# A change to a kernel

A Trainium2 kernel in Tile for eight cores. Each change is traced through the code before it is run; then its result is given, and at the end why.

## The reference

~~~python
import jax, jax.numpy as jnp
from jax import lax
import numpy as np
D_MODEL = 2048
BATCH = 1
SEQ = 256
DEPTH = 2
N_MIXERS = 2
N_HEADS = 16
HEAD_DIM = D_MODEL // N_HEADS
ATTN_WIDTH = N_HEADS * HEAD_DIM
MOBA_BLOCK = 256
MOBA_TOPK = 3
Q_CHUNK = 8
ROPE_THETA = 10000.0
CONV_WIDTH = D_MODEL
CONV_K = 31
RMS_EPS = 1e-6
LN_EPS = 1e-5
NEG = -1e30
N_ATTN_LAYERS = (DEPTH + 1) // 2
N_CONV_LAYERS = DEPTH // 2
kernel_name = "hybrid_moba_conformer_sandwich"
def rms_norm(x, g):
    xf = x.astype(jnp.float32)
    y = xf * lax.rsqrt(jnp.mean(xf * xf, axis=-1, keepdims=True) + RMS_EPS)
    return (y * g.astype(jnp.float32)).astype(x.dtype)
def layer_norm(x, g, b):
    xf = x.astype(jnp.float32)
    mu = jnp.mean(xf, axis=-1, keepdims=True)
    var = jnp.mean(jnp.square(xf - mu), axis=-1, keepdims=True)
    y = (xf - mu) * lax.rsqrt(var + LN_EPS)
    return (y * g.astype(jnp.float32) + b.astype(jnp.float32)).astype(x.dtype)
def apply_rope(t):
    s, d = t.shape[2], t.shape[3]
    half = d // 2
    inv_freq = 1.0 / (ROPE_THETA ** (jnp.arange(half, dtype=jnp.float32) * 2.0 / d))
    ang = jnp.arange(s, dtype=jnp.float32)[:, None] * inv_freq[None, :]
    cos, sin = jnp.cos(ang), jnp.sin(ang)
    tf = t.astype(jnp.float32)
    t1, t2 = tf[..., :half], tf[..., half:]
    return jnp.concatenate([t1 * cos - t2 * sin, t2 * cos + t1 * sin], axis=-1).astype(t.dtype)
def moba_attention(q, k, v):
    b, h, s, d = q.shape
    nb = -(-s // MOBA_BLOCK)
    pad = nb * MOBA_BLOCK - s
    kp = jnp.pad(k, ((0, 0), (0, 0), (0, pad), (0, 0)))
    vp = jnp.pad(v, ((0, 0), (0, 0), (0, pad), (0, 0)))
    k_blk = kp.reshape(b, h, nb, MOBA_BLOCK, d)
    v_blk = vp.reshape(b, h, nb, MOBA_BLOCK, d)
    k_mean = jnp.mean(k_blk.astype(jnp.float32), axis=3)
    scale = d ** -0.5
    q_blk = jnp.arange(s) // MOBA_BLOCK
    gate = jnp.einsum('bhsd,bhnd->bhsn', q.astype(jnp.float32), k_mean)
    past = jnp.arange(nb)[None, :] < q_blk[:, None]
    gate = jnp.where(past, gate, NEG)
    kk = min(MOBA_TOPK, nb)
    _, sel = lax.top_k(gate, kk)
    sel_valid = sel < q_blk[:, None]
    b_idx = jnp.arange(b)[:, None, None, None]
    h_idx = jnp.arange(h)[None, :, None, None]
    n_chunks = s // Q_CHUNK
    def chunk(c):
        start = c * Q_CHUNK
        qc = lax.dynamic_slice_in_dim(q, start, Q_CHUNK, axis=2)
        selc = lax.dynamic_slice_in_dim(sel, start, Q_CHUNK, axis=2)
        validc = lax.dynamic_slice_in_dim(sel_valid, start, Q_CHUNK, axis=2)
        j = start // MOBA_BLOCK
        k_own = lax.dynamic_index_in_dim(k_blk, j, axis=2, keepdims=False)
        v_own = lax.dynamic_index_in_dim(v_blk, j, axis=2, keepdims=False)
        k_sel = k_blk[b_idx, h_idx, selc]
        v_sel = v_blk[b_idx, h_idx, selc]
        s_own = jnp.einsum('bhqd,bhkd->bhqk', qc, k_own).astype(jnp.float32) * scale
        s_sel = jnp.einsum('bhqd,bhqnkd->bhqnk', qc, k_sel).astype(jnp.float32) * scale
        qpos = start + jnp.arange(Q_CHUNK)
        kpos = j * MOBA_BLOCK + jnp.arange(MOBA_BLOCK)
        s_own = jnp.where(kpos[None, :] <= qpos[:, None], s_own, NEG)
        s_sel = jnp.where(validc[..., None], s_sel, NEG)
        scores = jnp.concatenate(
            [s_own, s_sel.reshape(b, h, Q_CHUNK, kk * MOBA_BLOCK)], axis=-1)
        p = jax.nn.softmax(scores, axis=-1).astype(v.dtype)
        p_own = p[..., :MOBA_BLOCK]
        p_sel = p[..., MOBA_BLOCK:].reshape(b, h, Q_CHUNK, kk, MOBA_BLOCK)
        return (jnp.einsum('bhqk,bhkd->bhqd', p_own, v_own)
                + jnp.einsum('bhqnk,bhqnkd->bhqd', p_sel, v_sel))
    outs = lax.map(chunk, jnp.arange(n_chunks))
    return outs.transpose(1, 2, 0, 3, 4).reshape(b, h, s, d)
def moba_mixer(hn, w_in, w_out):
    b, s, _ = hn.shape
    proj = hn @ w_in
    q, k, v, z = jnp.split(proj, 4, axis=-1)
    to_heads = lambda t: t.reshape(b, s, N_HEADS, HEAD_DIM).transpose(0, 2, 1, 3)
    q, k, v = apply_rope(to_heads(q)), apply_rope(to_heads(k)), to_heads(v)
    o = moba_attention(q, k, v).transpose(0, 2, 1, 3).reshape(b, s, ATTN_WIDTH)
    return (o * jax.nn.silu(z)) @ w_out
def conformer_mixer(hn, w_in, b_in, w_dw, b_dw, ln_g, ln_b, w_out, b_out):
    proj = hn @ w_in
    ab = proj[..., :2 * CONV_WIDTH] + b_in
    z = proj[..., 2 * CONV_WIDTH:]
    a, g = jnp.split(ab, 2, axis=-1)
    u = a * jax.nn.sigmoid(g)
    u = lax.conv_general_dilated(
        u, w_dw[:, None, :].astype(u.dtype), window_strides=(1,),
        padding=((CONV_K - 1, 0),), dimension_numbers=('NWC', 'WIO', 'NWC'),
        feature_group_count=CONV_WIDTH) + b_dw
    u = jax.nn.silu(layer_norm(u, ln_g, ln_b))
    return (u * jax.nn.silu(z)) @ w_out + b_out
def setup_float32(seed: int = 0) -> dict:
    key = jax.random.key(0)
    ks = jax.random.split(key, 16)
    f32 = jnp.float32
    nrm = lambda k, shape, scale: jax.random.normal(k, shape, f32) * scale
    return {
        "x": nrm(ks[0], (BATCH, SEQ, D_MODEL), 1.0),
        "pre_norm_g": 1.0 + nrm(ks[1], (DEPTH, D_MODEL), 0.05),
        "post_norm_g": 1.0 + nrm(ks[2], (DEPTH, D_MODEL), 0.05),
        "attn_w_in": nrm(ks[3], (N_ATTN_LAYERS, D_MODEL, 4 * ATTN_WIDTH), D_MODEL ** -0.5),
        "attn_w_out": nrm(ks[4], (N_ATTN_LAYERS, ATTN_WIDTH, D_MODEL), ATTN_WIDTH ** -0.5),
        "conv_w_in": nrm(ks[5], (N_CONV_LAYERS, D_MODEL, 3 * CONV_WIDTH), D_MODEL ** -0.5),
        "conv_b_in": nrm(ks[6], (N_CONV_LAYERS, 2 * CONV_WIDTH), 0.02),
        "conv_w_dw": nrm(ks[7], (N_CONV_LAYERS, CONV_K, CONV_WIDTH), CONV_K ** -0.5),
        "conv_b_dw": nrm(ks[8], (N_CONV_LAYERS, CONV_WIDTH), 0.02),
        "conv_ln_g": 1.0 + nrm(ks[9], (N_CONV_LAYERS, CONV_WIDTH), 0.05),
        "conv_ln_b": nrm(ks[10], (N_CONV_LAYERS, CONV_WIDTH), 0.02),
        "conv_w_out": nrm(ks[11], (N_CONV_LAYERS, CONV_WIDTH, D_MODEL), CONV_WIDTH ** -0.5),
        "conv_b_out": nrm(ks[12], (N_CONV_LAYERS, D_MODEL), 0.02),
    }
def reference_float32(x, pre_norm_g, post_norm_g, attn_w_in, attn_w_out, conv_w_in, conv_b_in,
              conv_w_dw, conv_b_dw, conv_ln_g, conv_ln_b, conv_w_out, conv_b_out):
    for i in range(DEPTH):
        hn = rms_norm(x, pre_norm_g[i])
        li = i // N_MIXERS
        if i % N_MIXERS == 0:
            y = moba_mixer(hn, attn_w_in[li], attn_w_out[li])
        else:
            y = conformer_mixer(hn, conv_w_in[li], conv_b_in[li], conv_w_dw[li], conv_b_dw[li],
                                conv_ln_g[li], conv_ln_b[li], conv_w_out[li], conv_b_out[li])
        x = x + rms_norm(y, post_norm_g[i])
    return x
_drawn_inputs = setup_float32
def setup_float32(seed=0):
    import zlib
    import numpy as np
    out = dict(_drawn_inputs(seed))
    spreads = {}
    factors = {'conv_b_in': 4.332, 'conv_ln_b': 4.847}
    for name, (base, spread) in spreads.items():
        noise = np.random.default_rng([zlib.crc32(name.encode()), seed]).standard_normal(out[name].shape)
        drawn = base * np.exp(spread * noise) if base else spread * noise
        out[name] = __import__('jax').numpy.asarray(drawn.astype(out[name].dtype))
    for name, factor in factors.items():
        out[name] = (out[name] * factor).astype(out[name].dtype)
    return out
def setup_inputs():
    return {k: jnp.asarray(v).astype(jnp.bfloat16) for k, v in setup_float32(0).items()}
def reference(**inputs):
    out = reference_float32(**{k: v.astype(jnp.float32) for k, v in inputs.items()})
    return jax.tree.map(lambda v: v.astype(jnp.bfloat16), out)
~~~

## The kernel

This version passes the check below. Parts that the changes do not touch are left out, as marked.

~~~python
import math
import ml_dtypes
import numpy as np
import concourse.bass as bass
from concourse import mybir
BF = mybir.dt.bfloat16
F32 = mybir.dt.float32
I32 = mybir.dt.int32
ET = mybir.EngineType
ACTF = mybir.ActivationFunctionType
ALU = mybir.AluOpType
AX = mybir.AxisListType
ALLC = ("core_a", "core_b", "hbm")
def input_shard_spec():
    return {
        "attn_w_out": (None, ALLC, None),
        "conv_w_dw": (None, None, ALLC),
        "conv_b_dw": (None, ALLC),
        "conv_w_out": (None, None, ALLC),
        "conv_b_out": (None, ALLC),
    }
def _tables():
    p = np.arange(128)
    ident = np.eye(128)
    mask = np.where(p[None, :] > p[:, None], -1e30, 0.0)
    perm = np.zeros((128, 128))
    perm[(p + 64) % 128, p] = 1.0
    m32 = 0.5 * (p[:, None] % 32 == np.arange(32)[None, :])
    inv = 1.0 / (10000.0 ** (np.arange(64) * 2.0 / 128.0))
    ang = np.arange(256)[None, :] * inv[:, None]
    cos = np.concatenate([np.cos(ang), np.cos(ang)], 0)
    sin = np.concatenate([-np.sin(ang), np.sin(ang)], 0)
    b = np.concatenate([ident, mask, perm, m32, cos, sin], 1).astype(ml_dtypes.bfloat16)
    f = ident.astype(np.float32)
    return b, f
class _Engine:
    def __init__(self, log, name):
        self._log, self._name = log, name
    def __getattr__(self, op):
        return lambda *a, **k: self._log.append((self._name, op, a, k))
class _Program:
    def __init__(self):
        self.log = []
        for e in ("tensor", "vector", "scalar", "gpsimd", "sync"):
            setattr(self, e, _Engine(self.log, e))
    def groups(self):
        out, key, size = [], None, 0
        for i, (e, op, a, k) in enumerate(self.log):
            w = 1
            if e == "tensor":
                n = a[0].free_size() if callable(a[0].free_size) else a[0].free_size
                new = (e, a[0].tensor.name, n >= 128)
                w = 4 if n >= 128 else 1
            else:
                new = i
            if out and new == key and size + w <= 16:
                out[-1].append(i)
                size += w
            else:
                out.append([i])
                key, size = new, w
        return out
ORDER = [
    18, 12, 0, 1, 2, 14, 3, 13, 7, 5, 19, 6, 4, 8, 20, 10, 21, 9, 33, 11, 24, 22, 27, 23, 25, 28, 34, 29, 44, 30,
    26, 48, 45, 15, 49, 31, 17, 47, 16, 50, 37, 53, 38, 54, 32, 39, 35, 46, 43, 36, 55, 57, 41, 80, 40, 56, 42,
    81, 51, 82, 52, 83, 61, 85, 62, 65, 63, 58, 59, 66, 60, 72, 74, 67, 75, 64, 76, 73, 77, 68, 78, 69, 86, 79,
    70, 88, 89, 84, 71, 90, 91, 87, 92, -6, 117, 118, 120, 119, 121, 93, 122, 94, 124, 132, 95, 96, 127, 123, 97,
    98, 125, 99, 128, 100, 126, 129, 135, 136, 101, 133, 130, 131, 102, 137, 138, 134, 106, 103, 139, 104, -8,
    140, 107, 105, 141, 108, 109, 142, 144, -1, 110, 143, 145, 111, 112, 146, 147, -3, 157, 113, 158, 192, 114,
    153, 148, 115, 154, 116, 149, 155, 181, 156, 161, 150, 162, 169, 163, 182, 170, 151, 164, 184, 183, 159, 152,
    171, 193, 172, 173, 194, 231, 185, 174, 232, 201, 202, 203, 233, 204, 186, 195, 187, 205, 160, 165, 175, 166,
    188, 167, 176, 168, 177, 234, 178, 211, 189, 212, 179, 235, 190, 238, 180, 191, 239, 206, 207, 208, 209, 213,
    240, 210, 241, 246, 247, 248, 256, 249, 214, 215, 257, 216, 217, 218, 219, 236, 227, 259, 237, 258, 242, 228,
    260, 243, 250, 244, 261, 251, 245, 220, 221, 222, 252, 223, 224, 225, 253, 226, 196, 254, 229, 197, 255, 198,
    230, 199, 262, 200, 263, 354, 294, 295, 265, 296, 297, 355, 264, 289, 290, 291, 292, 298, 356, 299, 268, 357,
    269, 270, 266, 300, 271, 274, 301, 293, 302, 272, 267, 303, 273, 307, 308, 309, 310, 311, 312, 313, 314, 275,
    315, 316, 317, 318, 323, 319, 320, 276, 321, 322, 304, 279, 325, 305, 277, 280, 324, 306, 326, 281, 278, 327,
    330, 283, 328, 282, 331, 284, 329, 286, 285, 332, 287, -8, 334, 333, 288, 339, 335, -4, 358, 336, 337, 359,
    338, 360, 340, 341, 361, 342, 344, 362, 343, 346, 347, 363, 348, 351, 345, 349, 364, 365, 350, 352, 366, 353,
    367, 368, -17, 371, 369, 372, 370, 373, 374, 375, 376, 378, 377, 379, 380, 381, 382, 383,
]
def kernel(tc, ins, outs):
    nc = real = tc.nc
    G = [list(range(8))]
    tb, tf = _tables()
    tabb = nc.inline_tensor(tb, name="tabb")
    tabf = nc.inline_tensor(tf, name="tabf")
    out = outs[0]
    x = ins["x"]
    w0 = ins["attn_w_in"][0].rearrange("(k p) n -> p k n", p=128)
    wo0 = ins["attn_w_out"][0].rearrange("(k p) n -> p k n", p=128)
    w1 = ins["conv_w_in"][0].rearrange("(k p) n -> p k n", p=128)
    wo1 = ins["conv_w_out"][0].rearrange("(k p) n -> p k n", p=128)
    scale = 128.0 ** -0.5
    pid = nc.sync.partition_id()
    pida = nc.scalar.partition_id()
    pidp = nc.gpsimd.partition_id()
    with tc.sbuf_pool(name="sb", bufs=1) as sb, tc.psum_pool(name="ps", bufs=1) as pp:
        def T(shape, name, dt=BF, tag=None):
            return sb.tile(shape, dt, name=name, tag=tag or name)
        banks = {t: pp.tile([128, 512], F32, name=t, tag=t) for t in ("m0", "m1", "t0", "t1", "a0", "a1", "a2", "a3")}
        def P(shape, tag, name, dt=F32, at=0):
            n = int(np.prod(shape[1:]))
            ap = banks[tag][:] if dt == F32 else banks[tag][:].bitcast(dt)
            ap = ap[0:shape[0], at:at + n]
            if len(shape) == 3:
                ap = ap.rearrange("p (a b) -> p a b", a=shape[1])
            return ap
        xin = T([128, 2, 2048], "xin")
        xo = T([32, 2048], "xo")
        cbi = T([128, 128], "cbi")
        cb = T([128, 800], "cb")
        identf = T([128, 128], "identf", F32)
        vs = T([50, 128], "vs")
        vs2 = T([8, 128], "vs2")
        W0 = T([128, 16, 4, 256], "W0")
        WO0 = T([128, 2, 2048], "WO0")
        W1 = T([128, 16, 3, 256], "W1")
        WO1 = T([128, 16, 256], "WO1")
        Aq = T([8, 4, 256], "Aq")
        RY = [[T([128, 8, 128], f"RY{h}{c}") for c in range(2)] for h in range(2)]
        XA = [T([128, 8, 256], f"XA{h}") for h in range(2)]
        r2all = [T([128, 8, 16], f"r2all{h}", F32) for h in range(2)]
        RX1 = [T([128, 8, 32], f"RX1{h}") for h in range(2)]
        lnall = [T([8, 256], f"lnall{h}", F32) for h in range(2)]
        UZ = [[T([128, 8, 128], f"UZ{h}{c}") for c in range(2)] for h in range(2)]
        vrow = T([128, 2, 256], "vrow")
        fall = [T([128, 8, 1], f"fall{h}", F32) for h in range(2)]
        fin = [T([128, 8, 256], f"fin{h}") for h in range(2)]
        ident = cbi[:]
        maskU = cb[:, 0:128]
        perm = cb[:, 128:256]
        m32 = cb[:, 256:288]
        cosT = cb[:, 288:544]
        sinT = cb[:, 544:800]
        with tc.manual_schedule(engines={ET.PE, ET.Activation, ET.DVE, ET.Pool, ET.SP}):
            xv = x[0].rearrange("(t p) c -> p t c", p=128)
            kp = lambda ap: ap.rearrange("(k p) -> k p", p=128)
            def ldw0(i, c, n):
                nc.sync.dma_start(
                    out=W0[:, n * c:n * c + n, i, :], in_=w0[:, n * c:n * c + n, bass.ds(pid * 256 + 2048 * i, 256)])
            w1dma = []
            def ldw1(i, c):
                d = real.sync.dma_start(
                    out=W1[:, 4 * c:4 * c + 4, i, :], in_=w1[:, 4 * c:4 * c + 4, bass.ds(pid * 256 + 2048 * i, 256)])
                if len(w1dma) >= 2:
                    tc.add_manual_dep(
                        d.ins, w1dma[-2].ins.name,
                        mybir.DependencyInfo(mybir.DependencyClass.Sync, mybir.DependencyReason.DATA), reason="pace")
                w1dma.append(d)
            nc.scalar.dma_start(out=cbi[:], in_=tabb[:, 0:128])
            nc.scalar.preload_act_table_set("exp_and_others")
            nc.gpsimd.dma_start(out=vs[0:32, :], in_=ins["pre_norm_g"][:, :].rearrange("l (k p) -> (l k) p", p=128))
            def ldx(c):
                nc.sync.dma_start(out=xin[:, :, c * 512:(c + 1) * 512], in_=xv[:, :, c * 512:(c + 1) * 512])
            ldx(0)
            ldx(1)
            ldw0(0, 0, 4)
            ldx(2)
            ldw0(0, 1, 4)
            ldx(3)
            ldw0(0, 2, 4)
            ldw0(0, 3, 4)
            nc.sync.dma_start(out=cb[:], in_=tabb[:, 128:928])
            for c in range(2):
                ldw0(1, c, 4)
            nc.sync.dma_start(out=identf[:], in_=tabf[:, :])
            for t in range(2):
                nc.sync.dma_start(out=xo[16 * t:16 * t + 16, :], in_=x[0, bass.ds(pid * 16 + 128 * t, 16), :])
            for c in range(2, 4):
                ldw0(1, c, 4)
            nc.gpsimd.dma_start(out=vs[32:48, :], in_=kp(ins["post_norm_g"][0]))
            nc.gpsimd.dma_start(out=vs[48:50, :], in_=kp(ins["conv_b_dw"][0]))
            wd = ins["conv_w_dw"][0]
            nc.gpsimd.memset(Aq[0:1, 0:1, :], 0.0)
            nc.gpsimd.dma_start(out=Aq[1:8, :, :], in_=wd[3:31, :].rearrange("(q s) c -> q s c", s=4))
            nc.gpsimd.dma_start(out=Aq[0:1, 1:4, :], in_=wd[0:3, :].unsqueeze(0))
            for i in range(2):
                nc.gpsimd.dma_start(
                    out=vs2[2 * i:2 * i + 2, :], in_=kp(ins["conv_b_in"][0])[bass.ds(pidp * 2 + 16 * i, 2), :])
            nc.gpsimd.dma_start(
                out=vrow[:, 0, :],
                in_=ins["post_norm_g"][1:2, bass.ds(pidp * 256, 256)].broadcast_to([128, 256]))
            nc.gpsimd.dma_start(out=vrow[:, 1, :], in_=ins["conv_b_out"][0:1, :].broadcast_to([128, 256]))
            for i, nme in enumerate(("conv_ln_g", "conv_ln_b")):
                nc.gpsimd.dma_start(
                    out=vs2[4 + 2 * i:6 + 2 * i, :], in_=kp(ins[nme][0])[bass.ds(pidp * 2, 2), :])
            for i in (3, 2):
                for c in range(2):
                    ldw0(i, c, 8)
            for b in range(2):
                nc.sync.dma_start(out=WO0[:, :, b * 1024:(b + 1) * 1024], in_=wo0[:, :, b * 1024:(b + 1) * 1024])
            for i in (1, 0):
                for c in range(4):
                    ldw1(i, c)
            for c in range(2):
                ldw1(2, c)
            onesb = T([128, 128], "onesb")
            nc.vector.memset(onesb[:], 1.0)
            onesf = T([128, 128], "onesf", F32)
            nc.vector.memset(onesf[:], 1.0)
            pm8 = T([8, 2], "pm8", F32)
            nc.vector.memset(pm8[:, 0:1], 1.0 / 2048)
            nc.vector.memset(pm8[:, 1:2], -1.0 / 2048)
            ones8 = T([8, 128], "ones8", F32)
            nc.vector.memset(ones8[:], 1.0 / 2048)
            wrm = T([128, 256], "wrm")
            nc.vector.memset(wrm[:], 1.0)
            U = [T([128, 4, 284], f"U{m}") for m in range(2)]
            u2p = [T([128, 259], f"u2p{m}") for m in range(2)]
            for m in range(2):
                nc.gpsimd.memset(U[m][:, :, 0:28], 0.0)
                nc.gpsimd.memset(u2p[m][:, 0:3], 0.0)
            mhalf = T([128, 2], "mhalf", F32)
            nc.vector.memset(mhalf[:], -0.5)
            def rsqrt_pool(dst, src):
                n, w = dst.shape
                nc.gpsimd.tensor_tensor(dst, src, mhalf[0:n, 0:w], ALU.pow)
            with tc.collective(
                replica_groups=G,
                shared_outs=[t[:] for t in RY[0] + RY[1] + XA + UZ[0] + UZ[1] + fin + r2all + RX1 + lnall + fall],
                sems=20,
            ) as cc:
                nsem = iter(range(20))
                def exchange(dst, src, **pattern):
                    sem = cc.sems[next(nsem)]
                    inc = cc.remote_dma_broadcast_einops(dst, src, remote_sem=sem, **pattern)
                    cc.wait_inc(sem, inc, acquire=[dst])
                def ag(dst, src, pat="R p f -> S p R f"):
                    nc.gpsimd.exchange(dst, src, repeat=pat)
                def a2a(dst, src):
                    nc.gpsimd.exchange(dst, src, rearrange="R p S f -> S p R f")
                bc2 = lambda ap: ap.unsqueeze(1).broadcast_to([128, 2, 256])
                bcr = lambda ap, n: ap.unsqueeze(1).broadcast_to([128, n, 16])
                bcc = lambda ap, n: ap.unsqueeze(2).broadcast_to([128, n, 16])
                mm = nc.tensor.matmul
                fill = P([128, 256], "a1", "fill", at=256)
                def warm(n, start=False):
                    for _ in range(n):
                        real.tensor.matmul(
                            fill[:], onesb[:], wrm[:], start=start, stop=True, skip_group_check=True)
                warm(12, True)
                g0p = P([128, 32], "m1", "g0p", BF)
                nc.tensor.transpose(g0p[:], vs[0:32, :], ident[0:32, 0:32])
                gT = T([128, 32], "gT", F32)
                nc.vector.tensor_copy(gT[:], g0p[:])
                xg = T([128, 16, 256], "xg")
                ss8 = T([128, 8], "ss8", F32)
                junk = T([128, 512], "junk")
                junk2 = T([128, 512], "junk2")
                pq = P([128, 2, 256], "a0", "pq")
                pk = [P([128, 256], "a1", "pk0"), P([128, 256], "a2", "pk1")]
                def mmT(ps, i, ks):
                    for k in ks:
                        for h in range(2):
                            two = isinstance(ps, list)
                            mm(ps[h][:] if two else ps[:, h, :], W0[:, k, i, h * 128:(h + 1) * 128], xg[:, k, :],
                               start=(k == 0 and (two or h == 0)), stop=(k == 15), skip_group_check=True)
                def xtr(c):
                    tp = P([128, 4, 256], ("t0", "t1", "a2", "a3")[c], "tp", BF)
                    for k in range(4):
                        for t in range(2):
                            nc.tensor.transpose(
                                tp[:, k, t * 128:(t + 1) * 128],
                                xin[:, t, (4 * c + k) * 128:(4 * c + k + 1) * 128], ident)
                    nc.vector.tensor_tensor(
                        xg[:, 4 * c:4 * c + 2, :], tp[:, 0:2, :],
                        gT[:, 4 * c:4 * c + 2].unsqueeze(2).broadcast_to([128, 2, 256]), ALU.mult)
                    for k in (4 * c + 2, 4 * c + 3):
                        nc.scalar.activation(xg[:, k, :], tp[:, k % 4, :], ACTF.Copy, scale=gT[:, k:k + 1])
                def sq(c, t, on_act):
                    xc = xin[:, t, c * 512:(c + 1) * 512]
                    acc = ss8[:, t * 4 + c:t * 4 + c + 1]
                    if on_act:
                        nc.scalar.activation(junk2[:], xc, ACTF.Square, accum_out=acc)
                    else:
                        nc.vector.scalar_tensor_tensor(junk[:], xc, 1.0, xc, ALU.mult, ALU.mult, accum_out=acc)
                xtr(0)
                xtr(1)
                sq(0, 0, False)
                sq(0, 1, True)
                mmT(pq, 0, range(0, 4))
                xtr(2)
                sq(1, 0, False)
                sq(1, 1, True)
                mmT(pq, 0, range(4, 8))
                xtr(3)
                mmT(pq, 0, range(8, 16))
                sq(2, 0, False)
                sq(2, 1, True)
                qraw = T([128, 2, 256], "qraw")
                nc.scalar.copy(qraw[:], pq[:])
                sq(3, 0, False)
                sq(3, 1, True)
                ss = T([128, 2], "ss", F32)
                nc.vector.tensor_reduce(ss[:], ss8[:].rearrange("p (t c) -> p t c", t=2), AX.X, ALU.add)
                r0 = T([128, 2], "r0", F32)
                ssm = T([128, 2], "ssm", F32)
                nc.vector.tensor_scalar(ssm[:], ss[:], 1.0 / 2048, 1e-6, ALU.mult, ALU.add)
                rsqrt_pool(r0[:], ssm[:])
                Aq2 = T([8, 8, 4, 32], "Aq2")
                nc.gpsimd.tensor_copy(Aq2[:], Aq[:].rearrange("q s (j c) -> q j s c", j=8))
                mmT(pk, 1, range(0, 4))
                fl = lambda t: t[:].rearrange("p a b -> p (a b)")
                swq = P([128, 2, 256], "m0", "swq")
                mm(fl(swq), perm, fl(qraw), start=True, stop=True)
                mmT(pk, 1, range(4, 6))
                raq = T([128, 2, 256], "raq")
                nc.vector.tensor_tensor(raq[:], qraw[:], bc2(cosT), ALU.mult)
                rbq = T([128, 2, 256], "rbq")
                nc.vector.tensor_tensor(rbq[:], swq[:], bc2(sinT), ALU.mult)
                qr = T([128, 2, 256], "qr")
                nc.vector.tensor_tensor(qr[:], raq[:], rbq[:], ALU.add)
                r0w = T([128, 2, 128], "r0w", F32)
                nc.vector.tensor_copy(r0w[:], r0[:].unsqueeze(2).broadcast_to([128, 2, 128]))
                r0s = T([128, 2], "r0s", F32)
                nc.vector.tensor_scalar(r0s[:], r0[:], scale, None, ALU.mult)
                r0n = T([128, 2], "r0n", F32)
                nc.vector.tensor_scalar(r0n[:], r0[:], -scale, None, ALU.mult)
                mmT(pk, 1, range(6, 9))
                mmT(pk, 1, range(9, 11))
                r0p = P([128, 256], "m1", "r0p")
                for t in range(2):
                    mm(r0p[:, t * 128:(t + 1) * 128], r0w[:, t, :], identf[:], start=True, stop=True)
                xop = P([128, 16, 32], "m0", "xop", BF)
                for k in range(16):
# ... lines 327 to 340 left out
                nc.vector.tensor_copy(kraw[:, 1, :], pk[1][:])
                pz = [P([128, 2, 128], t, "pz") for t in ("a3", "a2")]
                def mmz(hf, ks):
                    for k in ks:
                        for h in range(2):
                            mm(pz[hf][:, h, :], W0[:, k, 3, h * 128:(h + 1) * 128],
                               xg[:, k, hf * 128:hf * 128 + 128],
                               start=(k == 0 and h == 0), stop=(k == 15), skip_group_check=True)
# ... lines 349 to 384 left out
                S = [P([128, 2, 128], "t0", "S0"), P([128, 2, 256], "t1", "S1")]
                for hf in range(2):
                    n = 128 * (hf + 1)
                    for h in range(2):
                        mm(S[hf][:, h, :], qr[:, h, hf * 128:hf * 128 + 128], kr[:, h, 0:n],
                           start=(h == 0), stop=False, skip_group_check=True)
                        mm(S[hf][:, h, hf * 128:n], ident, maskU, start=False, stop=True, skip_group_check=True)
                pv = [P([128, 256], f"a{t}", "pv") for t in range(2)]
                def mmv(t, ks):
                    for k in ks:
                        mm(pv[t][:], xg[:, k, t * 128:(t + 1) * 128], W0[:, k, 2, :], start=(k == 0), stop=(k == 15))
# ... lines 396 to 403 left out
                def soft_a(hf):
                    mx = T([128, 2], f"mx{hf}", F32)
                    nc.vector.tensor_reduce(mx[:], S[hf][:], AX.X, ALU.max)
                    nm = T([128, 2], f"nm{hf}", F32)
                    nc.vector.tensor_scalar(nm[:], mx[:], r0n[:, hf:hf + 1], None, ALU.mult)
                    for h in range(2):
                        nc.scalar.activation(
                            pe_[hf][:, h, :], S[hf][:, h, :], ACTF.Exp, bias=nm[:, h:h + 1], scale=r0s[:, hf:hf + 1],
                            accum_out=sm[hf][:, h:h + 1])
                def soft_b(hf):
                    rs = T([128, 2], f"rs{hf}", F32)
                    nc.vector.reciprocal(rs[:], sm[hf][:])
                    for h in range(2):
                        nc.vector.tensor_scalar(pn[hf][:, h, :], pe_[hf][:, h, :], rs[:, h:h + 1], None, ALU.mult)
                def zgate0(hf):
                    nc.vector.scalar_tensor_tensor(
                        zr[hf][:], pz[hf][:], 0.5,
                        r0b[:, hf * 128:hf * 128 + 128].unsqueeze(1).broadcast_to([128, 2, 128]), ALU.mult, ALU.mult)
                    nc.scalar.activation(zt[hf][:], zr[hf][:], ACTF.Tanh)
                def zgated0(hf):
                    nc.vector.scalar_tensor_tensor(sz0[hf][:], zt[hf][:], 1.0, zr[hf][:], ALU.add, ALU.mult)
                def ptr(hf):
                    for h in range(2):
                        for kt in range(hf + 1):
                            ks = slice(128 * kt, 128 * kt + 128)
                            nc.tensor.transpose(ptp[hf][:, h, ks], pn[hf][:, h, ks], ident)
                vv = T([128, 2, 256], "vv")
                oz = [T([128, 2, 128], f"oz{hf}") for hf in range(2)]
                def vcopy(t):
                    nc.scalar.activation(vv[:, t, :], pv[t][:], ACTF.Copy, scale=r0[:, t:t + 1])
                ot = [None, None]
                def attend(hf, tag):
                    O = P([128, 2, 128], tag, "O")
                    ot[hf] = O
                    for h in range(2):
                        hs = slice(h * 128, h * 128 + 128)
                        for kt in range(hf + 1):
                            mm(O[:, h, :], vv[:, kt, hs], pts[hf][:, h, 128 * kt:128 * kt + 128],
                               start=(h == 0 and kt == 0), stop=(kt == hf), skip_group_check=True)
                def ozg(hf):
                    nc.vector.tensor_tensor(oz[hf][:], ot[hf][:], sz0[hf][:], ALU.mult)
# ... lines 445 to 458 left out
                soft_b(1)
                snd = T([128, 2, 2, 8, 8, 16], "snd", tag="xin")
                def outp(hf, b, tag, on_act):
                    py = P([128, 4, 128], tag, "py")
                    for c4 in range(4):
                        ct = 4 * b + c4
                        for h in range(2):
                            mm(py[:, c4, :], WO0[:, h, ct * 128:(ct + 1) * 128], oz[hf][:, h, :],
                               start=(c4 == 0 and h == 0), stop=(h == 1), skip_group_check=True)
                    dst = snd[:, hf, b // 2, :, 4 * (b % 2):4 * (b % 2) + 4, :]
                    src = py[:].rearrange("p c (s t) -> p s c t", s=8)
                    if on_act:
                        nc.scalar.copy(dst, src)
                    else:
                        nc.vector.tensor_copy(dst, src)
                    if b % 2 == 1:
                        a2a(RY[hf][b // 2][:], snd[:, hf, b // 2, :, :, :].rearrange("p s c t -> p s (c t)"))
                H2 = range(2)
                Th = lambda shape, nme, dt=BF: [T(shape, f"{nme}_{h}", dt) for h in H2]
# ... lines 478 to 482 left out
                x1r = Th([128, 16, 16], "x1r")
                x1 = Th([128, 16, 16], "x1")
                x1q = Th([128, 16, 16], "x1q")
                yT = [[None, None], [None, None]]
                def red_y(hf, ch, tag):
                    yt = P([128, 8, 16], tag, "yT")
                    yT[hf][ch] = yt
                    for R in range(8):
                        mm(yt[:].rearrange("p c t -> p (c t)"), ident, RY[hf][ch][:, R, :],
                           start=(R == 0), stop=(R == 7))
                    cs = slice(8 * ch, 8 * ch + 8)
                    nc.scalar.activation(ysq[hf][:, cs, :], yt[:], ACTF.Square)
                    nc.vector.tensor_tensor(ygg[hf][:, cs, :], yt[:], bcc(pgg[:, cs], 8), ALU.mult)
                    nc.vector.tensor_tensor(
                        ygp[hf][:, cs, :], yt[:], bcc(vT[:, 32 + 8 * ch:40 + 8 * ch], 8), ALU.mult)
                rps = [None, None]
                def tok_rsqrt(hf, sqs, nme, lo=0, hi=16):
                    if lo == 0:
                        rps[hf] = P([16, 1], "a3", nme + "s", at=34 * hf + 17 * (nme == "r2"))
                    ps = rps[hf]
                    for c in range(lo, hi):
# ... lines 504 to 511 left out
                def tok_bcast(hf, rr, nme):
                    dg = T([16, 16], f"{nme}d{hf}", F32)
                    nc.vector.tensor_scalar(dg[:], identf[0:16, 0:16], rr[:], None, ALU.mult)
                    rb = P([128, 16], "a3", nme + "b", at=34 * hf + 17 * (nme == "r2") + 1)
                    mm(rb[:], onesf[0:16, :], dg[:], start=True, stop=True)
                    return rb
                r1t = [None, None]
                r2t = [None, None]
                def r1_a(hf):
                    r1t[hf] = tok_rsqrt(hf, ysq[hf], "r1")
                def r1_b(hf):
                    r1t[hf] = tok_bcast(hf, r1t[hf], "r1")
                    ts = slice(16 * hf, 16 * hf + 16)
                    nc.vector.tensor_tensor(yr_[hf][:], ygg[hf][:], bcr(r1t[hf][:], 16), ALU.mult)
                    nc.vector.tensor_tensor(x1g[hf][:], yr_[hf][:], xoTg[:, :, ts], ALU.add)
                    ag(XA[hf][:], x1g[hf][:].rearrange("p c t -> p (c t)"))
                def x1_a(hf):
                    nc.vector.tensor_tensor(x1r[hf][:], ygp[hf][:], bcr(r1t[hf][:], 16), ALU.mult)
                    nc.vector.tensor_tensor(x1[hf][:], x1r[hf][:], xoT[:, :, 16 * hf:16 * hf + 16], ALU.add)
                    nc.scalar.activation(x1q[hf][:], x1[hf][:], ACTF.Square)
                def x1_b(hf):
                    a2a(RX1[hf][:], x1[hf][:].rearrange("p (s m) t -> p s (m t)", s=8))
                def r2_a(hf):
                    r2t[hf] = tok_rsqrt(hf, x1q[hf], "r2")
                def r2_b(hf):
                    rb = tok_bcast(hf, r2t[hf], "r2")
                    ro = T([128, 16], f"r2o{hf}", F32)
                    nc.vector.tensor_copy(ro[:], rb[:])
                    ag(r2all[hf][:], ro[:])
# ... lines 541 to 543 left out
                def xt_a(hf):
                    nc.gpsimd.tensor_copy(
                        rxs[hf][:].rearrange("p m (r t) -> p m r t", r=8),
                        RX1[hf][:].rearrange("p r (m t) -> p m r t", m=2))
                def xt_b(hf, tag):
                    xtp = P([128, 256], tag, "xtp", BF)
                    for m in range(2):
                        nc.tensor.transpose(xtp[:, m * 128:(m + 1) * 128], rxs[hf][:, m, :], ident)
                    nc.scalar.copy(x1t[hf][:], xtp[:])
                ga = [[None, None], [None, None]]
                pz1 = [None, None]
                def hv(hf, k):
                    return XA[hf][:, :, 16 * k:16 * k + 16]
                def proj(hf, c, tag, part, ks=range(16)):
                    if tag:
                        ga[hf][c] = P([128, 2, 128], tag, "ga")
                    i = 1 - part
                    for k in ks:
                        mm(ga[hf][c][:, i, :], W1[:, k, i, c * 128:(c + 1) * 128], hv(hf, k),
                           start=(part == 0 and k == 0), stop=(k == 15), skip_group_check=True)
                def projz(hf, ks, tag=None):
                    if tag:
                        pz1[hf] = P([128, 2, 128], tag, "pz1")
                    for n in ks:
                        c, k = divmod(n, 16)
                        mm(pz1[hf][:, c, :], W1[:, k, 2, c * 128:(c + 1) * 128], hv(hf, k),
                           start=(n == 0), stop=(k == 15), skip_group_check=True)
                gl = {nme: [Th([128, 128], f"{nme}{c}") for c in H2] for nme in ("tg", "th", "thr", "thb", "ta")}
                def gate_a(hf, c):
                    tg, th = gl["tg"][c][hf], gl["th"][c][hf]
                    nc.vector.tensor_tensor(tg[:], ga[hf][c][:, 1, :], r2b[hf], ALU.mult)
                    nc.scalar.activation(th[:], tg[:], ACTF.Tanh, bias=bgh[:, c:c + 1], scale=0.5)
                def gate_b(hf, c):
                    th, thr, thb, ta = (gl[n][c][hf] for n in ("th", "thr", "thb", "ta"))
                    nc.vector.scalar_tensor_tensor(thr[:], th[:], 1.0, r2b[hf], ALU.add, ALU.mult)
                    nc.vector.tensor_scalar(thb[:], th[:], 1.0, vT2[:, c:c + 1], ALU.add, ALU.mult)
                def gate_c(hf, c):
                    th, thr, thb, ta = (gl[n][c][hf] for n in ("th", "thr", "thb", "ta"))
                    nc.vector.tensor_tensor(ta[:], ga[hf][c][:, 0, :], thr[:], ALU.mult)
                    nc.vector.tensor_tensor(
                        u2p[c][:, 3 + 128 * hf:131 + 128 * hf], ta[:], thb[:], ALU.add)
                reps = [[None, None], [None, None]]
                def spread(hf, c, tag):
                    rep = P([128, 4, 128], tag, "rep")
                    reps[hf][c] = rep
                    for j in range(4):
                        for s in range(4):
                            mm(rep[32 * s:32 * s + 32, j, :], ident[:, 32 * j:32 * j + 32],
                               u2p[c][:, s + 128 * hf:s + 128 * hf + 128],
                               start=(j == 0), stop=True, skip_group_check=True)
                def settle(hf, c, on_act=True):
                    dst = U[c][:, :, 28 + 128 * hf:156 + 128 * hf]
                    if on_act:
                        nc.scalar.copy(dst, reps[hf][c][:])
                    else:
                        nc.vector.tensor_copy(dst, reps[hf][c][:])
# ... lines 600 to 602 left out
                def conv(hf, c, tag):
                    if c == 0:
                        pcv[hf] = P([128, 2, 128], tag, "pcv")
                    for q in range(8):
                        for j in range(4):
                            mm(pcv[hf][32 * j:32 * j + 32, c, :], Wc[:, (c * 4 + j) * 8 + q, :],
                               U[c][:, j, 4 * q + 128 * hf:4 * q + 128 * hf + 128],
                               start=(q == 0), stop=(q == 7), skip_group_check=True)
                stl = Th([1, 2, 128], "stl", F32)
                pls = [None, None]
                def st_a(hf, c):
                    nc.scalar.activation(u[hf][:, c, :], pcv[hf][:, c, :], ACTF.Identity, bias=vT[:, 48 + c:49 + c])
                    nc.vector.tensor_tensor(usq[hf][:, c, :], u[hf][:, c, :], u[hf][:, c, :], ALU.mult)
                def st_b(hf):
                    ps = P([1, 2, 128], "a3", "pls")
                    pls[hf] = ps
                    for c in range(2):
                        for si, ua in enumerate((u[hf], usq[hf])):
                            mm(ps[:, si, :], onesb[:, 0:1], ua[:, c, :],
                               start=(c == 0 and si == 0), stop=(c == 1), skip_group_check=True)
                    nc.scalar.copy(stl[hf][:], pls[hf][:])
                    ag(lnall[hf][:], stl[hf][:].rearrange("p a t -> p (a t)"), "R p f -> S (R p) f")
# ... lines 625 to 628 left out
                def zg_a(hf):
                    nc.vector.scalar_tensor_tensor(zr1[hf][:], pz1[hf][:], 0.25, bch(r2b[hf]), ALU.mult, ALU.mult)
                    nc.scalar.activation(zt1[hf][:], zr1[hf][:], ACTF.Tanh, scale=2.0)
                def zg_b(hf):
                    nc.vector.scalar_tensor_tensor(sz1[hf][:], zt1[hf][:], 1.0, zr1[hf][:], ALU.add, ALU.mult)
# ... lines 634 to 643 left out
                vz = Th([128, 2, 128], "vz")
                uz = Th([128, 2, 128], "uz")
                mubs = [None, None]
                def ln_a(hf):
                    ms = P([128, 3], "a3", "ms", at=384)
                    mub = P([128, 128], "a3", "mub", at=256)
                    mm(ms[:, 0:2], lnall[hf][:, 0:128], pm8[:], start=True, stop=True)
                    mm(ms[:, 2:3], lnall[hf][:, 128:256], pm8[:, 0:1], start=False, stop=True, skip_group_check=True)
                    mm(mub[:], ones8[:], lnall[hf][:, 0:128], start=True, stop=True)
                    nc.vector.tensor_copy(smu[hf][:], ms[:, 0:1])
                    nc.vector.tensor_scalar(em[hf][:], ms[:, 1:2], smu[hf][:], 1e-5, ALU.mult, ALU.add)
                    nc.vector.tensor_scalar(varc[hf][:], ms[:, 2:3], em[hf][:], 1e-5, ALU.add, ALU.max)
                    rsqrt_pool(rstd[hf][:], varc[hf][:])
                    mubs[hf] = mub
                def ln_d(hf):
                    nc.vector.tensor_tensor(d0[hf][:], u[hf][:], bch(mubs[hf][:]), ALU.subtract)
                def ln_b(hf):
                    nc.vector.tensor_scalar(drs[hf][:], ident, rstd[hf][:], None, ALU.mult)
                    rsb[hf] = P([128, 128], "a3", "rsb", at=384)
                    mm(rsb[hf][:], onesb[:], drs[hf][:], start=True, stop=True)
                def ln_c(hf):
                    for c in range(2):
                        nc.vector.tensor_tensor(w_[hf][:, c, :], d0[hf][:, c, :], rsb[hf][:], ALU.mult)
                        nc.scalar.activation(
                            tl[hf][:, c, :], w_[hf][:, c, :], ACTF.Tanh, scale=gbh[:, c:c + 1], bias=gbh[:, 2 + c:3 + c])
                def ln_v(hf):
                    for c in range(2):
                        nc.vector.tensor_scalar(
                            v1[hf][:, c, :], w_[hf][:, c, :], vT2[:, 4 + c:5 + c], vT2[:, 6 + c:7 + c],
                            ALU.mult, ALU.add)
                def ln_u(hf):
                    for c in range(2):
                        nc.vector.tensor_tensor(vz[hf][:, c, :], v1[hf][:, c, :], sz1[hf][:, c, :], ALU.mult)
                        nc.vector.scalar_tensor_tensor(
                            uz[hf][:, c, :], tl[hf][:, c, :], 1.0, vz[hf][:, c, :], ALU.add, ALU.mult)
                        ag(UZ[hf][c][:], uz[hf][:, c, :])
                Y = [None, None]
                def outy(hf, c, tag=None):
                    if c == 0:
                        Y[hf] = P([128, 256], tag, "Y")
                        mm(Y[hf][:], onesb[0:1, :], vrow[0:1, 1, :], start=True, stop=False)
                    for r in range(8):
                        mm(Y[hf][:], UZ[hf][c][:, r, :], WO1[:, 2 * r + c, :], start=False, stop=(c == 1 and r == 7))
                yq1 = [T([128, 256], f"yq1_{h}", tag=t) for h, t in enumerate(("junk", "junk2"))]
                yb = Th([128, 256], "yb")
                pfs = Th([128, 1], "pfs", F32)
                fs = Th([128, 1], "fs", F32)
                fm = Th([128, 1], "fm", F32)
                rf = Th([128, 1], "rf", F32)
                of = Th([128, 256], "of")
                def fin_a(hf):
                    nc.scalar.activation(yq1[hf][:], Y[hf][:], ACTF.Square, accum_out=pfs[hf][:])
                    ag(fall[hf][:], pfs[hf][:])
                    nc.vector.tensor_tensor(yb[hf][:], Y[hf][:], vrow[:, 0, :], ALU.mult)
                def fin_b(hf):
                    nc.vector.tensor_reduce(fs[hf][:], fall[hf][:].rearrange("p r f -> p f r"), AX.X, ALU.add)
                    nc.vector.tensor_scalar(fm[hf][:], fs[hf][:], 1.0 / 2048, 1e-6, ALU.mult, ALU.add)
                    rsqrt_pool(rf[hf][:], fm[hf][:])
                    nc.vector.scalar_tensor_tensor(
                        of[hf][:], yb[hf][:], rf[hf][:], x1t[hf][:], ALU.mult, ALU.add)
                    ag(fin[hf][:], of[hf][:])
                def store(hf, eng):
                    eng.dma_start(
                        out=out[0, hf * 128:hf * 128 + 128, :].rearrange("p (r c) -> p r c", r=8), in_=fin[hf][:])
                def hold(dst, src):
                    nc.gpsimd.tensor_copy(dst, src)
                outp(0, 0, "a3", True)
                outp(0, 1, "m0", False)
                outp(0, 2, "t1", True)
                outp(0, 3, "a0", False)
                ptr(1)
                nc.scalar.copy(pts[1][:], ptp[1][:])
                mmz(1, range(9, 16))
                zgate0(1)
                mmv(1, range(0, 16))
                zgated0(1)
                vcopy(1)
                attend(1, "m0")
                ozg(1)
                red_y(0, 0, "t0")
                red_y(0, 1, "m1")
                r1_a(0)
                r1_b(0)
                x1_a(0)
                x1_b(0)
                r2_a(0)
                r2_b(0)
                outp(1, 0, "t1", True)
                outp(1, 1, "a0", True)
                outp(1, 2, "a2", False)
                outp(1, 3, "m0", True)
                for c in range(2, 4):
                    hold(W1[0:1, 4 * c, 2, 0:1], snd[0:1, 1, 1, 0, 0, 0:1])
                    nc.sync.ldw1(2, c)
                red_y(1, 0, "a1")
                red_y(1, 1, "t1")
                r1_a(1)
                r1_b(1)
                proj(0, 0, "t0", 0)
                proj(0, 1, "m1", 0)
                proj(0, 0, None, 1)
                proj(0, 1, None, 1)
                for c in range(2):
                    gate_a(0, c)
                    gate_b(0, c)
                    gate_c(0, c)
                x1_a(1)
                x1_b(1)
                r2_a(1)
                r2_b(1)
                xt_a(0)
                projz(0, range(0, 32), "a2")
                spread(0, 0, "a0")
                settle(0, 0)
                spread(0, 1, "m0")
                settle(0, 1)
                conv(0, 0, "t0")
                conv(0, 1, None)
                st_a(0, 0)
                st_a(0, 1)
                xt_a(1)
                hold(WO1[0:1, 0, 0:1], rxs[1][0:1, 0, 0:1])
                nc.sync.dma_start(out=WO1[:], in_=wo1)
                proj(1, 0, "a1", 0)
                proj(1, 1, "t1", 0)
                proj(1, 0, None, 1)
                proj(1, 1, None, 1)
                for c in range(2):
                    gate_a(1, c)
                    gate_b(1, c)
                    gate_c(1, c)
                st_b(0)
                zg_a(0)
                zg_b(0)
                ln_a(0)
                ln_d(0)
                ln_b(0)
                ln_c(0)
                ln_v(0)
                ln_u(0)
                spread(1, 0, "m1")
                settle(1, 0)
                spread(1, 1, "m0")
                settle(1, 1)
                projz(1, range(0, 32), "a0")
                conv(1, 0, "t0")
                conv(1, 1, None)
                st_a(1, 0)
                st_a(1, 1)
                st_b(1)
                zg_a(1)
                zg_b(1)
                ln_a(1)
                ln_d(1)
                ln_b(1)
                ln_c(1)
                ln_v(1)
                ln_u(1)
                xt_b(0, "t1")
                xt_b(1, "a1")
                outy(0, 0, "a2")
                outy(0, 1)
                fin_a(0)
                fin_b(0)
                outy(1, 0, "m1")
                outy(1, 1)
                fin_a(1)
                fin_b(1)
                groups = nc.groups()
                for g in ORDER or range(len(groups)):
                    if g < 0:
                        warm(-g)
                        continue
                    for i in groups[g]:
                        e, op, a, k = nc.log[i]
                        if op == "exchange":
                            exchange(*a, **k)
                        elif op == "ldw1":
                            ldw1(*a)
                        else:
                            getattr(getattr(real, e), op)(*a, **k)
        nc = real
# ... lines 826 to 828 left out
~~~

## The check

Each version is built for the chip and then run in the instruction-level simulator with its race detector on. The run must end, and the outputs must be finite and agree with the reference within bounds. A version can fail by a data race, a semaphore race, a deadlock, NaN or inf, wrong values, a read of memory that it has not written, or a refusal by the build. The simulator fills memory that was never written with NaN and refuses most reads of bytes that still belong to an earlier tile. Tile gives a tile its slot at its first write; tiles of one tag take their slots in the order in which the code first writes them, while other ready work may be reordered; a deadlock over slots is found when the kernel is built.

## Change 1, to the kernel above

~~~diff
--- before.py
+++ after.py
@@ -61,23 +61,24 @@
                 key, size = new, w
         return out
 ORDER = [
-    18, 12, 0, 1, 2, 14, 3, 13, 7, 5, 19, 6, 4, 8, 20, 10, 21, 9, 33, 11, 24, 22, 27, 23, 25, 28, 34, 29, 44, 30,
-    26, 48, 45, 15, 49, 31, 17, 47, 16, 50, 37, 53, 38, 54, 32, 39, 35, 46, 43, 36, 55, 57, 41, 80, 40, 56, 42,
-    81, 51, 82, 52, 83, 61, 85, 62, 65, 63, 58, 59, 66, 60, 72, 74, 67, 75, 64, 76, 73, 77, 68, 78, 69, 86, 79,
-    70, 88, 89, 84, 71, 90, 91, 87, 92, -6, 117, 118, 120, 119, 121, 93, 122, 94, 124, 132, 95, 96, 127, 123, 97,
-    98, 125, 99, 128, 100, 126, 129, 135, 136, 101, 133, 130, 131, 102, 137, 138, 134, 106, 103, 139, 104, -8,
-    140, 107, 105, 141, 108, 109, 142, 144, -1, 110, 143, 145, 111, 112, 146, 147, -3, 157, 113, 158, 192, 114,
-    153, 148, 115, 154, 116, 149, 155, 181, 156, 161, 150, 162, 169, 163, 182, 170, 151, 164, 184, 183, 159, 152,
-    171, 193, 172, 173, 194, 231, 185, 174, 232, 201, 202, 203, 233, 204, 186, 195, 187, 205, 160, 165, 175, 166,
-    188, 167, 176, 168, 177, 234, 178, 211, 189, 212, 179, 235, 190, 238, 180, 191, 239, 206, 207, 208, 209, 213,
-    240, 210, 241, 246, 247, 248, 256, 249, 214, 215, 257, 216, 217, 218, 219, 236, 227, 259, 237, 258, 242, 228,
-    260, 243, 250, 244, 261, 251, 245, 220, 221, 222, 252, 223, 224, 225, 253, 226, 196, 254, 229, 197, 255, 198,
-    230, 199, 262, 200, 263, 354, 294, 295, 265, 296, 297, 355, 264, 289, 290, 291, 292, 298, 356, 299, 268, 357,
-    269, 270, 266, 300, 271, 274, 301, 293, 302, 272, 267, 303, 273, 307, 308, 309, 310, 311, 312, 313, 314, 275,
-    315, 316, 317, 318, 323, 319, 320, 276, 321, 322, 304, 279, 325, 305, 277, 280, 324, 306, 326, 281, 278, 327,
-    330, 283, 328, 282, 331, 284, 329, 286, 285, 332, 287, -8, 334, 333, 288, 339, 335, -4, 358, 336, 337, 359,
-    338, 360, 340, 341, 361, 342, 344, 362, 343, 346, 347, 363, 348, 351, 345, 349, 364, 365, 350, 352, 366, 353,
-    367, 368, -17, 371, 369, 372, 370, 373, 374, 375, 376, 378, 377, 379, 380, 381, 382, 383,
+    18, 12, 0, 1, 2, 13, 3, 14, 7, 5, 15, 6, 16, 48, 8, 19, 4, 10, 33, 9, 11, 20, 24, 34, 27, 21, 28, 22, 29, 35,
+    30, 23, 26, 37, 25, 39, 17, 38, 36, 31, 44, 41, 32, 80, 40, 42, 81, 43, 45, 51, 82, 47, 52, 83, 46, 68, 85,
+    55, 65, 57, 66, 56, 69, 67, 72, 70, 61, 73, 62, 58, 71, 63, 59, 49, 60, 50, 53, 54, 64, 74, 75, 76, 77, 93,
+    78, 94, 86, 79, 97, 96, -1, 88, 95, 84, 89, 87, 90, 132, 92, -3, 98, 91, 124, 99, 125, 100, 127, 126, 128,
+    117, 129, 134, 118, 101, 120, 119, 102, 121, 130, 106, 122, 103, 107, 104, 123, 108, 131, 133, 136, 105, 135,
+    109, 137, -10, 110, 144, 111, 145, 112, -1, 139, 146, 147, 148, 140, 113, -1, 114, 141, 143, 142, -1, 149,
+    115, 116, 161, 196, 150, 157, 151, 158, 159, 138, 162, 152, 160, 153, 163, 185, 164, 169, 154, 170, 186, 171,
+    173, 187, 188, 155, 172, 179, 174, 165, 156, 189, 180, 175, 235, 176, 166, 190, 236, 167, 182, 191, 181, 237,
+    168, 183, 197, 177, 198, 192, 199, 178, 184, 242, 238, 239, 240, 241, 243, 193, 205, 206, 207, 208, 194, 210,
+    211, 246, 195, 209, 212, 213, 247, 214, 248, 215, 216, 217, 218, 244, 254, 249, 219, 220, 255, 221, 222, 223,
+    224, 225, 226, 231, 227, 256, 228, 229, 230, 257, 245, 232, 233, 250, 258, 260, 251, 259, 252, 234, 261, 253,
+    266, 262, 263, 293, 294, 295, 264, 296, 267, 303, 297, 265, 200, 268, 298, 299, 300, 301, 201, 302, 272, 202,
+    274, 203, 275, 273, 276, 204, 277, 278, 311, 312, 313, 314, 315, 269, 316, 317, 318, 319, 320, 279, 321, 322,
+    327, 323, 324, 325, 270, 280, 326, 304, 328, 281, 329, 305, 283, 306, 282, 285, 307, 286, 284, 308, 330, 271,
+    331, 309, 287, 290, 332, 310, 288, 291, 358, 333, 360, 289, 334, 359, 292, 361, -3, 337, 338, 335, 339, 340,
+    336, -2, 362, 341, 343, 342, 363, 364, 344, 345, 365, 346, 348, 366, 347, 350, 369, 367, 352, 349, 351, 368,
+    353, 355, 354, 356, 370, 357, 371, 372, -19, 375, 373, 376, 374, 377, 378, 379, 380, 382, 381, 383, 384, 385,
+    386, 387,
 ]
 def kernel(tc, ins, outs):
     nc = real = tc.nc
@@ -193,8 +194,6 @@
             for i in (1, 0):
                 for c in range(4):
                     ldw1(i, c)
-            for c in range(2):
-                ldw1(2, c)
             onesb = T([128, 128], "onesb")
             nc.vector.memset(onesb[:], 1.0)
             onesf = T([128, 128], "onesf", F32)
@@ -732,8 +731,8 @@
                 outp(1, 1, "a0", True)
                 outp(1, 2, "a2", False)
                 outp(1, 3, "m0", True)
-                for c in range(2, 4):
-                    hold(W1[0:1, 4 * c, 2, 0:1], snd[0:1, 1, 1, 0, 0, 0:1])
+                for c in range(4):
+                    hold(W1[0:1, 4 * c, 2, 0:1], x1[0][0:1, 0, 0:1])
                     nc.sync.ldw1(2, c)
                 red_y(1, 0, "a1")
                 red_y(1, 1, "t1")
~~~

### Trace

1. The hunks in order.
   - Hunk 1 replaces `ORDER`, the replay order of the logged groups. The top index goes from 383 to 387, and the warm counts change.
   - Hunk 2 removes the two direct calls `ldw1(2, c)` for c = 0, 1. They loaded `W1[:, 0:8, 2, :]`.
   - Hunk 3 makes the hold/`ldw1` pairs run over `range(4)`, and the hold source becomes `x1[0][0:1, 0, 0:1]` instead of `snd[...]`.

2. Does the count fit? The two new pairs add two `tensor_copy` entries and two `ldw1` entries. None of these is a tensor op, so each is a group of its own. 384 + 4 = 388 groups, 0..387, which agrees with the new top index.

3. The group numbers are found by counting back from the new end, with four matmuls of n >= 128 to a group.
   - `fin_b(1)` 383-387, `fin_a(1)` 380-382, `outy(1)` (17 matmuls) 375-379, `fin_b(0)` 370-374, `fin_a(0)` 367-369, `outy(0)` 362-366, `xt_b` 358-361.
   - `ln_u(1)` 352-357, `ln_v` 350-351, `ln_c` 346-349, `ln_b` 344-345, `ln_d` 343, `ln_a` 337-342, `zg` 334-336, `st_b(1)` 331-333, `st_a` 327-330.
   - `conv(1)` 311-326, `projz(1)` 303-310, spreads and settles 293-302.
   - `ln_u(0)` down to `ln_a(0)` 272-292, `zg` 269-271, `st_b(0)` 266-268, gates 254-265, `proj(1)` 238-253.
   - The `WO1` DMA 237, its hold 236, `xt_a(1)` 235, `st_a(0)` 231-234, `conv(0)` 215-230, spreads and settles 205-214, `projz(0)` 197-204, `xt_a(0)` 196.

4. Below that comes `tok_rsqrt`, which is partly left out. Three groups (matmuls, affine, pow) are taken for it. Then `r2_b(1)` is 192-195, `r2_a(1)` 189-191, `x1_b(1)` 188, `x1_a(1)` 185-187, gates(0) 173-184, `proj(0)` 157-172, `r1_b(1)` 152-156, `r1_a(1)` 149-151, `red_y(1,1)` 144-148, `red_y(1,0)` 139-143. The pairs then take 131-138 and `outp(1,*)` takes 117-130. Holds are 131, 133, 135, 137; loads are 132, 134, 136, 138.

5. Can that assumption be off by one? The old numbering has holds 131, 133 and loads 132, 134. The old `ORDER` plays 132 right after 124, before 125, 127, 128 and 129 have filled `snd[:, 1, 1]`. If 132 were a hold, the passing kernel would read unwritten `snd` bytes. So 132 is a load, as counted. The `WO1` pair (236, then 237) also appears in the right relative order.

6. Is `x1[0]` written before the new holds read it? `r2_b(0)` is 113-116, `r2_a(0)` 110-112, `x1_b(0)` 109 and `x1_a(0)` 106-108, with `x1` written by 107. The new order has `106, 122, 103, 107, 104, 123, 108, 131, 133`. The write comes first, and `x1` has a tag of its own. Source and target are both [1,1] bf16 in SBUF, which GpSimd can access.

7. Does each hold come before its load? The logged `ldw1` carries only `(2, c)`, and the replay loop follows `ORDER`.
   - c = 0: load 132 is played after `90`; hold 131 is played much later, after `108`.
   - c = 1: load 134 is played after `129`; hold 133 comes directly after 131.
   - c = 2: the order reads `133, 136, 105, 135`, so the load is before the hold.
   - c = 3: the order reads `109, 137, ... 159, 138`, so the hold is before the load.

   For c = 0, 1, 2 the hold is the later write to bytes that the DMA also writes. Tile orders the two by issue, so the copy waits for the DMA. No race results, but the weight is overwritten.

8. Which weights are lost? `W1[0:1, 4 * c, 2, 0:1]` for c = 0, 1, 2 is partition 0, k = 0, 4, 8, column 0. These are input rows 0, 512 and 1024 of the first z channel on each core. Nothing reloads them: 138 covers only k = 12..15. `projz(0)` (197-204) and `projz(1)` (303-310) both read them.

9. Was the same fault harmless before? In the old order load 132 (k = 8) also preceded hold 131, so one element was lost. The value put there was an `snd` entry, one core's partial attention output. That is 256 terms of size well under one, times weights of about 1/45, so a few hundredths, near the weight's own 0.022. That explains why the passing version tolerates it.

10. How large is it now? `x1` is `x` plus a post-normed y, with a spread near 1.4. Three weights of 0.022 become a value of order 1, so the z channel gains about v·(h0 + h512 + h1024), of spread 2.4 against a true spread of 1. One of 256 channels on each of eight cores is affected. The mean square of silu(z) there is roughly nine times the normal one, so y is off by about sqrt(8·9/2048), near 0.19 in relative rms. The post norm scales y to about 1, so the output error is near 0.19 against an output spread near 1.7, about ten percent. It is finite and far above bf16 rounding. The exact bound is not printed.

11. Are all z loads issued before `projz`? 138 precedes 197, and 132, 134 and 136 are earlier still. The pacing dep on `w1dma[-2]` always points backwards, so no cycle arises.

12. Bank reuse in the new order:
    - t0: `proj(0,0)` is read by 178 before conv group 215.
    - m0: `outp(1,3)` is read by 129 before 210, and settle 214 precedes 298.
    - a0: settle 209 precedes 303.
    - a2: 126 precedes 197, and 269 precedes 362.
    - m1: 97 precedes 161.

    Each reader stands before the next writer.

13. Do the warm matmuls clear accumulation bits in a1? They use `start=True` on that bank, and by the Trainium skill's PSUM page such a matmul clears the whole bank's written bits in its quadrants. `red_y(1,0)` accumulates over 139 and 140, and the list reads `-1, 139, 146, 147, 148, 140, 113, -1`, with no warm between them. `proj(1,0)` has none inside 238-253 either. This closes.

14. Weighing: the shapes, the `x1` source, bank reuse and the load-before-read order all close. The fault is steps 7 to 10. On every schedule, three z weights per core end as an `x1` value, because the holds are issued after their loads. The forecast is finite but wrong values. The doubt left is the width of the bound and the unseen body of `tok_rsqrt`, which step 5 largely settles.

Verdict before the run: it gives wrong values (chance of passing: 20 in 100).

### Result

The version gave wrong values.

~~~text
AssertionError: relative error 9.363478e-02 > 2e-2
assert 0.09363477620703536 < 0.02
~~~

## Trying a fix

Steps 7 and 8 found it. The new `ORDER` plays loads 132, 134 and 136 before holds 131, 133 and 135, so three z weights per core end as `x1` values; step 10's ten percent matches the message's 9.363478e-02 against the bound 2e-2.

~~~diff
--- before.py
+++ after.py
@@ -65,6 +65,6 @@
     30, 23, 26, 37, 25, 39, 17, 38, 36, 31, 44, 41, 32, 80, 40, 42, 81, 43, 45, 51, 82, 47, 52, 83, 46, 68, 85,
     55, 65, 57, 66, 56, 69, 67, 72, 70, 61, 73, 62, 58, 71, 63, 59, 49, 60, 50, 53, 54, 64, 74, 75, 76, 77, 93,
-    78, 94, 86, 79, 97, 96, -1, 88, 95, 84, 89, 87, 90, 132, 92, -3, 98, 91, 124, 99, 125, 100, 127, 126, 128,
-    117, 129, 134, 118, 101, 120, 119, 102, 121, 130, 106, 122, 103, 107, 104, 123, 108, 131, 133, 136, 105, 135,
+    78, 94, 86, 79, 97, 96, -1, 88, 95, 84, 89, 87, 90, 92, -3, 98, 91, 124, 99, 125, 100, 127, 126, 128,
+    117, 129, 118, 101, 120, 119, 102, 121, 130, 106, 122, 103, 107, 104, 123, 108, 131, 132, 133, 134, 105, 135, 136,
     109, 137, -10, 110, 144, 111, 145, 112, -1, 139, 146, 147, 148, 140, 113, -1, 114, 141, 143, 142, -1, 149,
     115, 116, 161, 196, 150, 157, 151, 158, 159, 138, 162, 152, 160, 153, 163, 185, 164, 169, 154, 170, 186, 171,
~~~

Each hold now follows the write of `x1[0]` in group 107 and precedes its own load, so every load overwrites the held element. All 388 groups stay, each once, and the loads keep their relative order, so the pacing still points backwards. They remain ahead of `projz(0)` at 197. No space is added. The small risks are the left-out body of `tok_rsqrt`, on which the numbering rests, and a second source of error under the first. Chance of passing: 93 in 100.

The patched version passed the check.

The pass confirms that playing each hold before its load brings the error within the bound, and it supports the assumed three groups for the partly left-out `tok_rsqrt`; it isolates no single weight, and the patched version was not run on a chip. The patch cures the fault. It gives up the early places of loads 132 and 134, which now wait for `x1[0]`.

## Why change 1 failed

The rule comes from the code: the replay order is the program order, and Tile keeps two writes of the same bytes in it. Before the change, the loads for c = 0 and 1 were direct and had no hold, and hold 133 preceded load 134 for c = 3; only for c = 2 was load 132 played before hold 131, which cost one weight per core and stayed within the bound. A chip would compute with the same overwritten weights; this follows from the code, not run.

The trace in hindsight. The forecast of the trace was right and reached the real cause, which the pass of the patched version bears out. Step 7 decided it by comparing hold and load positions, and steps 8 to 10 sized the damage near the printed error. Three steps are false in a detail. Step 5 says that 125, 127, 128 and 129 fill `snd[:, 1, 1]`; by the same count 125, 127 and 128 are matmuls, and the copies into it are 126 and 129. The element that the old hold reads comes from 126, which the old order also plays after 132, so the conclusion of the step stands. Step 12 says "`proj(0,0)` is read by 178"; gates(0) run 173-184, six per c, so the last read of that bank is 177 (`ta`), and 178 writes `u2p`. Group 177 still precedes 215. Step 13 says that the warm matmuls use `start=True`; the replay loop calls `warm(-g)`, whose `start` defaults to `False`, and only the earlier `warm(12, True)` sets it. The replayed ones therefore clear no bits in a1 and write only its columns from 256 on, so the conclusion of the step stands. Steps 4 and 5 rested on an assumed three groups for the partly left-out `tok_rsqrt`; the size of the error and the pass after the reordering support that count. The size of the `snd` value in step 9 was an estimate. The result settles that the bound, 2e-2, is tighter than the error.

To carry over. When a replay list is regenerated for a log in which a dummy write paces a DMA into the same bytes, check for each pair that the dummy write is replayed before its DMA; otherwise it overwrites the loaded data.
